# A change to a kernel

A Trainium2 kernel in raw Bass. Each change is traced through the code before it is run; then its result is given, and at the end why.

## The inputs

From the reference program:

~~~python
D_MODEL = 1024
BATCH = 1
SEQ = 256
DEPTH = 2
N_BRANCH = 4
BRANCH_W = 256
GM_GROUPS = 4
GM_CHUNK = 128
GM_GD = BRANCH_W // GM_GROUPS
POOL_WINDOWS = (2, 4, 8, 16)
POOL_GD = BRANCH_W // len(POOL_WINDOWS)
ATT_HEADS = 4
ATT_HD = BRANCH_W // ATT_HEADS
IDX_HEADS = 4
IDX_HD = 32
TOPK_MAX = 256
Q_BLOCK = 128
REL_BUCKETS = 32
REL_MAX_DIST = 128
CONV_K = 31
D_FF = 2816
EPS = 1e-6
IN_SIZES = (2 * BRANCH_W, BRANCH_W, BRANCH_W, BRANCH_W, BRANCH_W, IDX_HEADS * IDX_HD, IDX_HD, IDX_HEADS, 2 * BRANCH_W, N_BRANCH * D_MODEL)
IN_COLS = 2 * BRANCH_W + 4 * BRANCH_W + IDX_HEADS * IDX_HD + IDX_HD + IDX_HEADS + 2 * BRANCH_W + N_BRANCH * D_MODEL
HEAD_DIM = 64
ROPE_DIM = HEAD_DIM // 4
ROPE_THETA = 500000.0
NEG_INF = -1e30
RMS_EPS = 1e-6
NSA_HEADS = 4
NSA_CMP_LEN = 32
NSA_CMP_STRIDE = 16
NSA_CMP_HIDDEN = 128
NSA_SEL_LEN = 64
NSA_SEL_TOPK = 16
NSA_WINDOW = 512
NSA_FORCE_SCORE = 1e4
DIL_PATTERNS = ((128, 1), (512, 4), (2048, 16))
DIL_HEADS_PER_GROUP = 2
def setup_inputs(seed=0):
    out = dict(first_inputs(seed))
    for name, value in second_inputs(seed + 1).items():
        if name != "x":
            out[name + "_2"] = value
    return out
def setup_inputs(seed=0):
    import zlib
    import numpy as np
    out = dict(_drawn_inputs(seed))
    spreads = {}
    factors = {'gm_v_g': 3.156,
     'conv_b': 2.726,
     'conv_ln_b': 4.887,
     'ada_b_2': 5.201,
     'norm_g_2': 6.042,
     'nsa_cmp_pe_2': 8.0,
     'nsa_cmp_w1_2': 2.702,
     'fox_f_bias_2': 3.029}
    for name, (base, spread) in spreads.items():
        noise = np.random.default_rng([zlib.crc32(name.encode()), seed]).standard_normal(out[name].shape)
        drawn = base * np.exp(spread * noise) if base else spread * noise
        out[name] = jnp.asarray(drawn.astype(out[name].dtype))
    for name, factor in factors.items():
        out[name] = (out[name] * factor).astype(out[name].dtype)
    return out
~~~

## The kernel

This version passes the check below. Parts that the changes do not touch are left out, as marked.

~~~python
from contextlib import ExitStack
import numpy as np
import concourse.bass as bass
from concourse import mybir
F32 = mybir.dt.float32
F32R = mybir.dt.float32r
ALU = mybir.AluOpType
ACT = mybir.ActivationFunctionType
AX = mybir.AxisListType
P = 128
D = 1024
C = D // P
T = 256
FF = 2816
NF = FF // P
DEPTH = 2
RING = 3
UNITS = 33
LAYER_UNITS = 3 * UNITS
SLOT = 2096
# ... lines 21 to 29 left out
NQ_U, KV_U, VG_U, DQK_U, FQK_U, DV_U, FV_U, DVF_U, W1_U, GATES2, BR2, OUT2 = 0, 1, 2, 3, 6, 9, 10, 11, 12, 14, 26, 29
# ... lines 31 to 33 left out
COLS2 += [[(2962 + 256 * i, 256)] for i in range(12)]
V1_PRE1, V1_POST1, V1_PREM, V1_POSTM, V1_PRE2, V1_POST2, V1_PS, V1_CB, V1_LG, V1_LB, V1_DW, V1_N = 0, 8, 16, 24, 32, 40, 48, 50, 52, 54, 56, 118
V2_G, V2_B, V2_PE, V2_N = 0, 24, 96, 128
# ... lines 37 to 43 stand in the diff
ROPED = [0, 1, 3, 4, 5]
CHUNK2 = {"w0": 0, "w1": 1, "d2": 2, "f0": 3, "f1": 4, "f2": 5}
SIDE1 = {2: ["gm0"], 3: ["gm1"], 4: ["pool0"], 5: ["pool1"], 7: ["idx 0"], 8: ["idx 1"], 9: ["convh"],
         **{10 + j: [f"top {j}", f"tap {j}"] for j in range(8)},
         18: ["ln1", "qk 0"], 19: ["ln2", "qk 1"], 20: ["ln3", "tr 0"], 21: ["pv 0", "tr 1"], 22: ["pv 1"]}
# ... lines 49 to 51 left out
    def done(self, who, what):
        names = self.order.setdefault((who, self.section), {})
        assert what not in names, what
        names[what] = len(names) + 1
        self.newest[who] = what
        return 1
    def at(self, who, what, section=None):
        if self.known is None:
            return 1
        section = section or self.section
        value = self.known[(who, section)][what]
        for s, times in (("setup", 1), ("block1", DEPTH), ("block2", DEPTH), ("end", 1)):
            if s == section:
                break
            value += times * len(self.known.get((who, s), {}))
        if section == self.section and section.startswith("block"):
            return value + self.layer * len(self.known[(who, section)])
        return value + ((DEPTH - 1) * len(self.known[(who, section)]) if section.startswith("block") else 0)
# ... lines 70 to 73 left out
def window(ap, dims):
    return bass.AP(ap.tensor, ap.offset, [list(ap.ap[0])] + [list(d) for d in dims])
def program(nc, known, i, out):
    m = Counts(known)
    at, done = m.at, m.done
    with ExitStack() as ctx:
# ... lines 80 to 84 left out
        hi = sb("hi", [P, RING, SLOT], F32R)
        lo = sb("lo", [P, RING, SLOT], F32R)
        XT = sb("XT", [P, C, T])
        NH = sb("NH", [P, C, T], F32R)
        NL = sb("NL", [P, C, T], F32R)
        T8 = sb("T8", [P, C, T])
        BH = sb("BH", [P, 8, T], F32R)
        BL = sb("BL", [P, 8, T], F32R)
        arena = sb("arena", [P, 21700])
        used = {"shared": 0, "block1": 0, "block2": 0}
        def place(where, *shape):
            size = int(np.prod(shape))
            a = used[where] + (used["shared"] if where != "shared" else 0)
            used[where] += size
            assert used["shared"] + max(used["block1"], used["block2"]) <= 21700
            v = arena[:, a:a + size]
            if len(shape) == 2:
                v = v.rearrange("p (a b) -> p a b", b=shape[1])
            if len(shape) == 3:
                v = v.rearrange("p (a b c) -> p a b c", b=shape[1], c=shape[2])
            return v
        ident = place("shared", P)
# ... lines 107 to 110 left out
        eps = place("shared", 1)
        rms = place("shared", 3, T)
# ... lines 113 to 124 left out
        G = place("block1", 32, T)
        SA, HF = G[:, 0:2, :], G[:, 2:4, :]
# ... lines 127 to 148 left out
        ms = place("block1", 8)
# ... lines 150 to 161 left out
        NQ = place("block2", 2, T)
        KVC = place("block2", 16 + T)
        KSW = G2[:, 8, :]
        KSD = place("block2", 2, T)
        VSW = place("block2", 2, 140)
        DQK = place("block2", 6, T)
# ... lines 168 to 178 left out
        ROPE = place("block2", 2, T)
        SWAP = place("block2", P)
# ... lines 181 to 186 stand in the diff
        PC = place("block2", 8, 16)
        CMK = place("block2", 2, 16)
        CMB = place("block2", 2, 16)
        CN = place("block2", 3, 8)
        GT = place("block2", 2, 12)
# ... lines 192 to 197 stand in the diff
        tick = sb("tick", [P, 4])
        pool_tick = sb("pool_tick", [P, 2])
        ps = ctx.enter_context(nc.psum_tensor("ps", [P, 8, 512], F32))
# ... lines 201 to 207 left out
        hidden_hi = sem("hidden_hi")
        hidden_lo = sem("hidden_lo")
# ... lines 210 to 219 left out
        pe_done, act_done, dve_done, pool_done = sem("pe_done"), sem("act_done"), sem("dve_done"), sem("pool_done")
        sems = {"pe": pe_done, "act": act_done, "dve": dve_done, "pool": pool_done}
# ... lines 222 to 231 left out
        def _(sp):
# ... lines 233 to 251 left out
            def rows(w, k):
# ... lines 253 to 328 left out
        def _(pool):
# ... lines 330 to 335 left out
            def take_wait(k):
                nc.gpsimd.tensor_tensor(pool_tick[:, k:k + 1], eps, eps, ALU.mult)
            def load_rows(block, l):
                def rows(dst, src):
# ... lines 340 to 350 left out
            def ada(l, s):
                w = i["ada_w_2"][l].rearrange("(c p) n -> p c n", p=P)
                with pool.Fori(0, 9) as k:
# ... lines 354 to 358 left out
                    nc.gpsimd.tensor_tensor(ADW[1], ADW[1], spread(cond, 2, ADA[1][1]), ALU.mult).then_inc(ada_fold, 1)
                    for n, half in enumerate((4, 2)):
                        pool.wait_ge(ada_fold, 3 * a + n + 1)
                        nc.gpsimd.tensor_tensor(ADW[1][:, 0:half], ADW[1][:, 0:half], ADW[1][:, half:2 * half], ALU.add).then_inc(ada_fold, 1)
                    pool.wait_ge(ada_fold, 3 * a + 3)
                    pool.wait_ge(ada_out, a + 1)
                    nc.gpsimd.tensor_tensor(acc_ada[:, ADA_V:], ADW[1][:, 0], ADW[1][:, 1], ALU.add).then_inc(ada_sum[1], 1)
            def scale_group(p_tile, g, slot):
# ... lines 367 to 371 left out
                last.then_inc(pool_done, done("pool", f"p {g}"))
# ... lines 373 to 375 left out
            for block in (1, 2):
# ... lines 377 to 386 left out
                with pool.Fori(0, DEPTH) as l:
                    m.layer = l
                    pool.wait_ge(dve_done, at("dve", "gains"))
                    take_wait(0)
                    load_rows(block, DEPTH - 1)
                    if block == 1:
# ... lines 393 to 398 left out
                        nc.gpsimd.memset(CH[:, :, 0:30], 0.0).then_inc(pool_done, done("pool", "pads"))
                    else:
                        for k in range(2):
# ... lines 402 to 407 stand in the diff
                    for u in range(UNITS):
                        for work in (SIDE1 if block == 1 else SIDE2).get(u, ()):
                            if block == 1 and work[:2] == "qk":
                                scale_group(P1, int(work[3:]), int(work[3:]))
                            elif work == "qk d2":
# ... lines 413 to 417 left out
                        if block == 1 and u in (BR1 + 1, BR1 + 2):
                            k = u - BR1
                            pool.wait_ge(dve_done, at("dve", f"gated {k}"))
                            if k == 2:
                                pool.wait_ge(pool_done, at("pool", "sum 1"))
                            nc.gpsimd.tensor_tensor(T8[:, :, :], G[:, 0:8, :] if k == 1 else T8[:, :, :], G[:, 8 * k:8 * k + 8, :],
                                                    ALU.add).then_inc(pool_done, done("pool", f"sum {k}"))
                        if block == 2 and u == BR2 + 2:
                            pool.wait_ge(dve_done, at("dve", "gated 1"))
                            nc.gpsimd.tensor_tensor(T8[:, :, :], G2[:, 0:8, :], G2[:, 16:24, :],
                                                    ALU.add).then_inc(pool_done, done("pool", "sum 1"))
                    if block == 1:
                        pool.wait_ge(dve_done, at("dve", "xm 3"))
                        take_wait(1)
# ... lines 432 to 446 left out
        def _(act):
            def split_hi(block, l, q, s, pos=0):
# ... lines 449 to 451 left out
                for dst, src in split_pieces(block, pos, s, hi):
                    last = nc.scalar.activation(dst, src, ACT.Copy)
                last.then_inc(hi_ready, 1)
            def settle():
                act.wait_ge(act_done, at("act", m.newest["act"]))
            def unit_out(block, l, q, s):
# ... lines 458 to 464 stand in the diff
                        act.wait_ge(dve_done, at("dve", f"{x} {b}"))
                    nc.scalar.activation(T8[:, 2 * b:2 * b + 2, :], XT[:, 2 * b:2 * b + 2, :], ACT.Square)\
                        .then_inc(act_done, done("act", f"{name} sq{b}"))
                root(name, 3)
# ... lines 469 to 483 left out
            def post(name, block, l, before, q):
# ... lines 485 to 487 left out
                                         ACT.Square).then_inc(act_done, done("act", f"{name} sq{b}"))
                root(name, 3)
# ... lines 490 to 499 stand in the diff
                split_hi(block, l, b + 1, 0)
                silu(block, l, F, 1, b, 1, 1, 1)
                hidden_parts(F, 0)
                def body(i, more):
                    split_hi(block, l, b + i, 1)
                    silu(block, l, F, 2 * i, b + i - 1, 2, 2, 0)
                    if more is not None:
                        split_hi(block, l, b + i, 2, more)
# ... lines 508 to 513 stand in the diff
                    body(i, 0)
                body(NF // 2 - 1, -1)
                if not last_of_layer:
# ... lines 517 to 525 left out
            def turned_out(g):
                act.wait_ge(pe_done, at("pe", f"tr {g}"))
# ... lines 528 to 530 left out
            def heads_out(name, chunk):
                act.wait_ge(pe_done, at("pe", f"pv {name}"))
                nc.scalar.activation(BH[:, chunk, :], ps[:, 7, 0:T], ACT.Copy).then_inc(act_done, done("act", f"bh {chunk}"))
            def evac1(l, u):
                if u < BR1:
                    unit_out(1, l, 11 + u // 3, u % 3)
                bank = ps[:, u % 3, :]
                if u in (U_GATE, V_GATE):
                    ins = nc.scalar.activation((UT if u == U_GATE else VG)[:, :, :], bank.rearrange("p (a t) -> p a t", a=2), ACT.Gelu_apprx_tanh)
                elif u == POOL_U:
                    act.wait_ge(pool_done, at("pool", "pads"))
# ... lines 542 to 555 left out
            def side1(l, work):
                if work == "gm1":
                    act.wait_ge(dve_done, at("dve", "b0"))
                    nc.scalar.activation(BH[:, 0:2, :], BT, ACT.Copy).then_inc(act_done, done("act", "bh b0"))
                elif work == "pool1":
# ... lines 561 to 566 left out
                    nc.scalar.activation(BH[:, 2:4, :], BT, ACT.Copy).then_inc(act_done, done("act", "bh b1"))
                elif work[:3] == "idx":
# ... lines 569 to 571 left out
                    for h in range(4):
                        if h >= 2 or t:
                            act.wait_ge(dve_done, at("dve", f"score {t} {h - 2}" if h >= 2 else f"score 0 {h + 2}"))
                        nc.scalar.activation(REL[:, h % 2, 0:w], ps[:, 3 + h, 0:w], ACT.Relu, scale=32 ** -0.5)\
                            .then_inc(act_done, done("act", f"rel {t} {h}"))
                elif work == "ln1":
                    act.wait_ge(dve_done, at("dve", "xc"))
                    act.wait_ge(dve_done, at("dve", "bl b1"))
# ... lines 580 to 586 stand in the diff
                    act.wait_ge(dve_done, at("dve", "lnx"))
                    for c in range(2):
                        ins = nc.scalar.activation(BT[:, c, :], ACC[:, c, :], ACT.Silu, bias=vec[:, V1_LB + c:V1_LB + c + 1],
                                                   scale=vec[:, V1_LG + c:V1_LG + c + 1])
                    ins.then_inc(act_done, done("act", "b3"))
                    act.wait_ge(act_done, at("act", "b3"))
                    nc.scalar.activation(BH[:, 6:8, :], BT, ACT.Copy).then_inc(act_done, done("act", "bh b3"))
# ... lines 594 to 599 left out
            def evac2(l, u):
                if u < BR2 and u not in (W1_U, W1_U + 1):
                    unit_out(2, l, 11 + u // 3, u % 3)
                bank = ps[:, u % 3, :]
# ... lines 604 to 628 left out
            def side2(l, work):
                what, _, g = work.partition(" ")
                if work == "dup":
                    act.wait_ge(pe_done, at("pe", "dup"))
# ... lines 633 to 639 stand in the diff
                    act.wait_ge(act_done, at("act", "fabs"))
                    nc.scalar.activation(LE[:, :, 0:6], LE[:, :, 0:6], ACT.Exp, scale=-1.0).then_inc(act_done, done("act", "fexp"))
                    act.wait_ge(dve_done, at("dve", "fexp1"))
                    nc.scalar.activation(LE[:, :, 0:6], LE[:, :, 0:6], ACT.Ln).then_inc(act_done, done("act", "fln"))
                elif work == "fox":
                    act.wait_ge(pe_done, at("pe", "fox"))
                    nc.scalar.activation(CT, ps[:, 7, 0:16].rearrange("p (a b) -> p a b", a=2), ACT.Copy)
                    for k, b in enumerate((3, 4)):
                        nc.scalar.activation(CS[:, 2 * k:2 * k + 2, :], ps[:, b, :].rearrange("p (a t) -> p a t", a=2), ACT.Copy)
                    for k in range(2):
                        ins = nc.scalar.activation(CS[:, 4 + k, :], ps[:, 5 + k, 0:T], ACT.Copy)
# ... lines 651 to 659 stand in the diff
                    nc.scalar.activation(VC2[0:16], ps[0:16, 4, 384:448], ACT.Copy).then_inc(act_done, done("act", "w2"))
                elif work == "cqk":
                    act.wait_ge(dve_done, at("dve", "cnm"))
                    nc.scalar.activation(PC, PC, ACT.Exp, scale=0.125).then_inc(act_done, done("act", "cexp"))
                elif work == "ctr":
                    act.wait_ge(pe_done, at("pe", "ctr"))
# ... lines 666 to 668 left out
                elif what == "qk":
                    k = GROUPS2.index(g)
                    softmax_exp(P2, k, k % 3)
                    if g == "d2":
                        act.wait_ge(dve_done, at("dve", "dmax"))
                        nc.scalar.activation(DE[:, 0, :], DE[:, 0, :], ACT.Exp).then_inc(act_done, done("act", "dexp"))
# ... lines 675 to 678 left out
            def gated_parts():
                for b in range(4):
                    act.wait_ge(dve_done, at("dve", f"y {b}"))
                    nc.scalar.activation(NH[:, 2 * b:2 * b + 2, :], T8[:, 2 * b:2 * b + 2, :], ACT.Copy).then_inc(act_done, done("act", f"yh {b}"))
            m.section = "setup"
            act.wait_ge(pe_done, at("pe", "vec0"))
            nc.scalar.activation(vec0, ps[:, 0, 0:16], ACT.Copy).then_inc(act_done, done("act", "vec0"))
            act.wait_ge(act_done, at("act", "vec0"))
            nc.scalar.activation(cond, vec0[:, 0:8], ACT.Silu)
            act.wait_ge(pe_done, at("pe", "bias rows"))
            nc.scalar.activation(bias_rows.rearrange("p a b -> p (a b)")[0:4], ps[0:4, 1, :], ACT.Copy).then_inc(act_done, done("act", "bias rows"))
# ... lines 690 to 694 left out
            act.wait_ge(pool_done, at("pool", "eps"))
# ... lines 696 to 700 left out
            for block in (1, 2):
                m.section = f"block{block}"
                with act.Fori(0, DEPTH) as l:
# ... lines 704 to 706 left out
                    nc.scalar.activation(vec[:, 0:n], ps[:, 1, 0:n], ACT.Copy).then_inc(act_done, done("act", "vec"))
# ... lines 708 to 710 left out
                    F = ((block - 1) * DEPTH + l) * 2
# ... lines 712 to 742 left out
        def _(dve):
            def mine(what):
                dve.wait_ge(dve_done, at("dve", what))
            def settle():
                mine(m.newest["dve"])
            def take_wait():
                nc.vector.memset(tick[:, 0:1], 0.0)
            def split_lo(block, l, q, s, pos=0):
                dve.wait_ge(hi_ready, unit_number(block, l, 3 * q + s) + 1)
# ... lines 752 to 767 stand in the diff
                inverse_root(name, ps[:, bank, 0:T], EPS, rms[:, 1, :], rms[:, 0, :], rms[:, 2, :])
            def pre(name, gain, shift):
                def scaled(c):
                    nc.vector.scalar_tensor_tensor(out=T8[:, c, :], in0=XT[:, c, :], scalar=gain[:, c:c + 1], in1=rms[:, 1, :],
                                                   op0=ALU.mult, op1=ALU.mult).then_inc(dve_done, done("dve", f"{name} n{c}"))
                scaled(0)
                for c in range(C):
# ... lines 775 to 777 left out
                    part = NH[:, c, :].bitcast(F32)
# ... lines 779 to 784 left out
            def post(name, gain, x):
# ... lines 786 to 792 left out
                for b in range(4):
# ... lines 794 to 797 left out
                    nc.vector.tensor_tensor(pair, pair, T8[:, 2 * b:2 * b + 2, :], ALU.add).then_inc(dve_done, done("dve", f"{x} {b}"))
                mine(x + " 3")
            def gated_add(gate, x, l, before, q):
                for c in range(C):
# ... lines 802 to 809 left out
                    ins = nc.vector.scalar_tensor_tensor(out=XT[:, c, :], in0=ps[:, 4 + c // 2, T * (c % 2):T * (c % 2) + T],
                                                         scalar=gate[:, c:c + 1], in1=XT[:, c, :], op0=ALU.mult, op1=ALU.add)
# ... lines 812 to 814 left out
            def gate_times_up(F, f, bank, par):
                dve.wait_ge(silu_ready, NF * F + f + 1)
# ... lines 817 to 826 stand in the diff
                    if c == 0:
                        ins = nc.vector.tensor_scalar(acc_ada[:, 0:ADA_V], ADW[0][:, c, :], cond[:, 0:1], None, ALU.mult)
                    else:
                        dve.wait_ge(ada_step, 7 * a + c)
                        ins = nc.vector.scalar_tensor_tensor(out=acc_ada[:, 0:ADA_V], in0=ADW[0][:, c, :], scalar=cond[:, c:c + 1],
                                                             in1=acc_ada[:, 0:ADA_V], op0=ALU.mult, op1=ALU.add)
                    ins.then_inc(ada_step if c < C - 1 else ada_sum[0], 1)
            def ffn(block, l, b, F, last_of_layer, half):
# ... lines 835 to 839 left out
                def body(i, more):
# ... lines 841 to 846 left out
                    if more != -1 and block == 1:
                        ada_column(a)
                    split_lo(block, l, b + i, 2)
# ... lines 850 to 856 stand in the diff
                body(NF // 2 - 1, -1)
                if not last_of_layer:
                    split_lo(block, l, b + 11, 1, b * 3 + UNITS + 1)
            def negated_logits(p_tile, g, slot, masks, by_head=None):
                dve.wait_ge(pe_done, at("pe", f"qk {g}"))
                if by_head is None:
                    take_wait()
                else:
# ... lines 865 to 868 left out
                    take_wait()
# ... lines 870 to 876 left out
            def factor(g, gate=None):
                dve.wait_ge(act_done, at("act", f"exp {g}"))
                if gate is None:
                    nc.vector.reciprocal(FAC[:, g, :], DEN[:, g, :]).then_inc(dve_done, done("dve", f"factor {g}"))
                else:
                    nc.vector.reciprocal(FAC[:, g, :], DEN[:, g, :]).then_inc(dve_done, done("dve", f"recip {g}"))
# ... lines 883 to 893 left out
            def side1(l, work):
                what, _, g = work.partition(" ")
                if work == "gm0":
                    dve.wait_ge(act_done, at("act", f"ev {V_GATE}"))
                    take_wait()
# ... lines 899 to 920 left out
                elif work == "pool0":
# ... lines 922 to 928 left out
                    for k, W in enumerate((A, B)):
                        rows = slice(64 * k, 64 * k + 64)
# ... lines 931 to 986 left out
                elif work == "ln1":
                    dve.wait_ge(pe_done, at("pe", "lnmean"))
                    nc.vector.tensor_tensor(ACC, ACC, spread(ps[:, 5, 0:T], 1, 2), ALU.subtract).then_inc(dve_done, done("dve", "xc"))
                elif work == "ln2":
                    mean_square("ln", 6)
                    nc.vector.tensor_tensor(ACC, ACC, spread(rms[:, 1, :], 1, 2), ALU.mult).then_inc(dve_done, done("dve", "lnx"))
# ... lines 993 to 1000 left out
            def side2(l, work):
                what, _, g = work.partition(" ")
                if work[:4] == "rope":
# ... lines 1004 to 1013 left out
                    else:
                        dst = NQ if u == NQ_U else DQK[:, 2 * (u - DQK_U):2 * (u - DQK_U) + 2, :]
                        ins = nc.vector.tensor_tensor(dst, RT[:, 0], RT[:, 1], ALU.add)
                    ins.then_inc(dve_done, done("dve", f"rope {u}"))
                    mine(f"rope {u}")
                elif work == "ke":
                    dve.wait_ge(pool_done, at("pool", "pads"))
# ... lines 1021 to 1027 stand in the diff
                    dve.wait_ge(act_done, at("act", "fexp"))
                    nc.vector.tensor_scalar(LE[:, :, 0:6], LE[:, :, 0:6], 1.0, None, ALU.add).then_inc(dve_done, done("dve", "fexp1"))
                    nc.vector.tensor_scalar(FL[:, :, 0:6], LF[:, :, 0:6], 0.0, -8.0, ALU.min, ALU.mult).then_inc(dve_done, done("dve", "fmin"))
# ... lines 1031 to 1038 left out
                elif work == "cqk":
                    dve.wait_ge(pe_done, at("pe", "cqk"))
# ... lines 1041 to 1047 left out
                    nc.vector.tensor_tensor(PC, PC, spread(CN[:, 0, :], 2, 16), ALU.subtract).then_inc(dve_done, done("dve", "cnm"))
# ... lines 1049 to 1054 left out
                    nc.vector.tensor_reduce(CN[:, 1, :], PC, AX.X, ALU.add).then_inc(dve_done, done("dve", "csum"))
# ... lines 1056 to 1058 left out
                    nc.vector.reciprocal(CN[:, 2, :], CN[:, 1, :]).then_inc(dve_done, done("dve", "crec"))
                    mine("crec")
                    nc.vector.tensor_tensor(window(CN[:, 2, :], [[4, 2], [2, 2], [1, 2]]), window(CN[:, 2, :], [[4, 2], [2, 2], [1, 2]]),
                                            window(GT[:, 0, :], [[3, 2], [6, 2], [12, 2]]), ALU.mult).then_inc(dve_done, done("dve", "cfac"))
                    mine("cfac")
                    nc.vector.tensor_tensor(PC, PC, spread(CN[:, 2, :], 2, 16), ALU.mult).then_inc(dve_done, done("dve", "pc"))
# ... lines 1065 to 1132 left out
            for block in (1, 2):
                m.section = f"block{block}"
                with dve.Fori(0, DEPTH) as l:
# ... lines 1136 to 1159 left out
                    F = ((block - 1) * DEPTH + l) * 2
# ... lines 1161 to 1206 left out
        def _(pe):
            def take_wait():
                nc.tensor.matmul(ps[:, 3, 0:1], zero[:, 0:P], zero[:, 0:1], start=True, stop=True)
            def ready(block, l, q, s):
                pe.wait_ge(lo_ready, unit_number(block, l, 3 * q + s) + 4)
            def three(dst, wh, wl, xh, xl, start, stop, weights_still=True, skip=False):
                pairs = ((wh, xh), (wh, xl), (wl, xh)) if weights_still else ((xh, wh), (xh, wl), (xl, wh))
                for k, (a, b) in enumerate(pairs):
                    last = nc.tensor.matmul(dst, a, b, start=start and k == 0, stop=stop and k == 2, skip_group_check=skip)
                return last
# ... lines 1217 to 1245 left out
            def ffn(block, l, b, F, name, half):
                for k in range(4):
                    nc.tensor.matmul(ps[:, 4 + k, :], zero[:, 0:P], zero[:, P:640], start=True, stop=False, skip_group_check=True)
                def gate_up(q, s, bank, f):
                    ready(block, l, q, s)
                    if not isinstance(f, int) or f >= 2:
                        pe.wait_ge(hidden_ready, NF * F + f - 1)
                    if isinstance(f, int) and f == 0:
                        first_channels(name, ps[:, bank, :], s).then_inc(unit_used, 1)
                        return
                    channels(ps[:, bank, 0:T], s, T, 0)
                    channels(ps[:, bank, T:2 * T], s, T, P).then_inc(unit_used, 1)
                def down(q, s, i, final):
                    ready(block, l, q, s)
                    pe.wait_ge(hidden_lo, NF * F + 2 * i + 2)
                    for n in range(2 * C):
# ... lines 1262 to 1268 stand in the diff
                def body(i, ada):
                    if ada:
# ... lines 1271 to 1287 left out
            def scores(g, q, k, free):
                if free is not None:
                    pe.wait_ge(*free)
                for e in range(2):
                    rows = slice(64 * e, 64 * e + 64)
                    for t, (o, w) in enumerate(SPAN):
                        last = nc.tensor.matmul(ps[:, 3 + e, o:o + w], q[rows, P * t:P * t + P], k[rows, 0:w], start=True, stop=True)
                last.then_inc(pe_done, done("pe", f"qk {g}"))
            def turned(p_tile, g, slot, free):
                pe.wait_ge(pool_done, at("pool", f"p {g}"))
# ... lines 1298 to 1302 left out
                last.then_inc(pe_done, done("pe", f"tr {g}"))
            def values(g, v, first, last_one, free):
# ... lines 1305 to 1307 left out
                for e in range(2):
                    rows = slice(64 * e, 64 * e + 64)
                    nc.tensor.matmul(ps[rows, 7, 0:T], v(0, e), PT[:, e, 0:T], start=first, stop=False, skip_group_check=True)
                    last = nc.tensor.matmul(ps[rows, 7, P:T], v(1, e), PT[:, e, T:CAUSAL], start=False, stop=last_one, skip_group_check=True)
                last.then_inc(pe_done, done("pe", f"pv {g}"))
            def unit1(l, u):
                q, s = 11 + u // 3, u % 3
                ready(1, l, q, s)
                bank = ps[:, u % 3, :]
# ... lines 1317 to 1359 left out
            def side1(l, work):
# ... lines 1361 to 1373 left out
                elif work == "pool1":
                    pe.wait_ge(dve_done, at("dve", "pd"))
                    take_wait()
                    for k in range(4):
                        rows = slice(64 * (k % 2), 64 * (k % 2) + 64)
# ... lines 1379 to 1381 left out
                elif what == "idx":
# ... lines 1383 to 1385 left out
                    for h in range(4):
                        rows = slice(32 * h, 32 * h + 32)
# ... lines 1388 to 1410 left out
            def unit2(l, u):
                q, s = 11 + u // 3, u % 3
                ready(2, l, q, s)
                bank = ps[:, u % 3, :]
                if 3 <= u < BR2:
                    before = u - 2 if u == W1_U else u - 3
                    pe.wait_ge(act_done, at("act", "hid" if before in (W1_U, W1_U + 1) else f"ev {before}"))
# ... lines 1418 to 1420 left out
                elif u in (DV_U, FV_U):
                    for t in range(2):
                        last = tokens(bank[:, T * t:T * t + T], s, T, 0, T, t)
                elif u == DVF_U:
                    tokens(bank[:, 0:262], s, 262, 0, 262, 0)
                    last = tokens(ps[:, 6, 0:262], s, 262, 0, 262, 1)
# ... lines 1427 to 1440 stand in the diff
                    channels(bank[:, 0:T], s, T, 0)
                    last = channels(bank[:, T:2 * T], s, T, P)
# ... lines 1443 to 1453 left out
            def side2(l, work):
# ... lines 1455 to 1468 left out
                elif work == "fox":
# ... lines 1470 to 1475 left out
                    for h in range(6):
                        b, o = ((3, 0), (3, T), (4, 0), (4, T), (5, 0), (6, 0))[h]
# ... lines 1478 to 1485 stand in the diff
                    pe.wait_ge(act_done, at("act", "w2"))
                    for e in range(2):
                        rows = slice(64 * e, 64 * e + 64)
# ... lines 1489 to 1492 left out
                    last.then_inc(pe_done, done("pe", "cqk"))
                elif work == "ctr":
# ... lines 1495 to 1501 left out
                    last.then_inc(pe_done, done("pe", "ctr"))
# ... lines 1503 to 1509 left out
                elif what == "qk":
                    k, j = GROUPS2.index(g), int(g[1])
                    qk = {"d": lambda: (DQK[:, j, :], DQK[:, 3 + j, :]), "s": lambda: (NQ[:, j, :], KSD[:, 0, :]),
# ... lines 1513 to 1528 left out
            nc.tensor.transpose(ps[:, 0, 0:16], vrow[0:16, :], ident[0:16, 0:16]).then_inc(pe_done, done("pe", "vec0"))
# ... lines 1530 to 1549 left out
            for block in (1, 2):
                m.section = f"block{block}"
                with pe.Fori(0, DEPTH) as l:
# ... lines 1553 to 1557 left out
                    F = ((block - 1) * DEPTH + l) * 2
# ... lines 1559 to 1614 left out
    both = np.concatenate([half, half], 1)
# ... lines 1616 to 1626 left out
    ins = {n: nc.dram_tensor(f"in_{n}", s, mybir.dt.float32, kind="ExternalInput").ap() for n, s in shapes.items()}
# ... lines 1628 to 1640 left out
~~~

## The check

Each version is built for the chip and then run in the instruction-level simulator with its race detector on. The run must end, and the outputs must be finite and agree with the reference within bounds. A version can fail by a data race, a semaphore race, a deadlock, NaN or inf, wrong values, a read of memory that it has not written, or a refusal by the build. The simulator fills memory that was never written with NaN and refuses most reads of bytes that still belong to an earlier tile.

## Change 1, to the kernel above

~~~diff
--- before.py
+++ after.py
@@ -37,7 +37,7 @@
 GROUPS2 = ["d0", "d1", "d2", "s0", "w0", "s1", "w1", "f0", "f1", "f2"]
 SIDE2 = {1: ["rope0"], 2: ["rope1"], 3: ["dup"], 4: ["rope3"], 5: ["rope4"], 6: ["rope5"],
          7: ["qk d0"], 8: ["qk d1", "ke"], 9: ["qk d2"], 11: ["lf"], 12: ["fox", "tr d0"], 13: ["pv d0", "tr d1", "hid"],
-         14: ["pv d1", "tr d2", "w2"], 15: ["pv d2", "cqk"], 16: ["ctr", "qk s0"], 17: ["tr s0", "qk w0"],
+         14: ["pv d1", "tr d2", "hidt"], 15: ["w2", "pv d2", "cqk"], 16: ["ctr", "qk s0"], 17: ["tr s0", "qk w0"],
          18: ["cpv 0", "pv s0", "tr w0", "qk s1"], 19: ["pv w0", "tr s1", "qk w1"],
          20: ["cpv 1", "pv s1", "tr w1", "qk f0"], 21: ["pv w1", "tr f0", "qk f1"],
          22: ["pv f0", "tr f1", "qk f2"], 23: ["pv f1", "tr f2"], 24: ["pv f2"]}
@@ -181,6 +181,7 @@
         DUP = place("block2", 2, P)
         KE = G2[:, 6:8, :]
         W2 = place("block2", 192)
+        HT = place("block2", P)
         HID = place("block2", 2, 16)
         KC2 = place("block2", 16)
         VC2 = place("block2", 64)
@@ -192,6 +193,7 @@
         FB = place("block2", 8)
         DE = place("block2", 3, 12)
         D4 = place("block2", 3, 4)
+        KEH, KEL = (v[:, 4:8, :].rearrange("p a t -> p (a t)").rearrange("p (j n) -> p j n", n=32) for v in (BH, BL))
         Z = T8[:, 0:4, :].rearrange("p (r a) t -> p r a t", r=2)
         RT = T8[:, 4:8, :].rearrange("p (r a) t -> p r a t", r=2)
         zero = sb("zero", [P, 640], mybir.dt.bfloat16)
@@ -402,6 +404,8 @@
                             small(W2[:, 64 * k:64 * k + 64], i["nsa_cmp_w2_2"][l, 0])
                         small(W2[:, 128:192], i["nsa_cmp_w2_2"][l, 1])
                         small(FB[:, 0:6], i["fox_f_bias_2"][l].partition_broadcast(P))
+                        for part in (KEH, KEL):
+                            nc.gpsimd.tensor_copy(part, window(zero[:, 0:1], [[0, 32], [0, 32]]))
                         nc.gpsimd.memset(KVC[:, T:T + 16], 0.0).then_inc(pool_done, done("pool", "pads"))
                     if block == 1:
                         ada(l, 0)
@@ -458,7 +462,9 @@
                 act.wait_ge(unit_used, unit_number(block, l, 3 * q + s) + 4)
             def root(name, bank):
                 act.wait_ge(pe_done, at("pe", name + " stat"))
-                nc.scalar.activation(rms[:, 0, :], ps[:, bank, 0:T], ACT.Sqrt, bias=eps).then_inc(act_done, done("act", name + " root"))
+                nc.scalar.activation(rms[:, 0, :], ps[:, bank, 0:T], ACT.Ln, bias=eps).then_inc(act_done, done("act", name + " log"))
+                act.wait_ge(act_done, at("act", name + " log"))
+                nc.scalar.activation(rms[:, 0, :], rms[:, 0, :], ACT.Exp, scale=-0.5).then_inc(act_done, done("act", name + " root"))
             def squares(name, x):
                 for b in range(4):
                     if x:
@@ -490,10 +496,10 @@
             def silu(block, l, F, f, q, s, bank, par):
                 unit_out(block, l, q, s)
                 nc.scalar.activation(SA[:, par, :], ps[:, bank, 0:T], ACT.Silu).then_inc(silu_ready, 1)
-            def hidden_parts(F, f):
+            def hidden_parts(F, f, place=0):
                 for k in range(2):
                     act.wait_ge(hidden_ready, NF * F + f + k + 1)
-                    nc.scalar.activation(BH[:, k, :], HF[:, k, :], ACT.Copy).then_inc(hidden_hi, 1)
+                    nc.scalar.activation(BH[:, place + k, :], HF[:, k, :], ACT.Copy).then_inc(hidden_hi, 1)
             def ffn(block, l, b, F, last_of_layer):
                 split_hi(block, l, b, 2)
                 silu(block, l, F, 0, b, 0, 0, 0)
@@ -508,6 +514,9 @@
                     silu(block, l, F, 2 * i + 1, b + i, 0, 0, 1)
                     if more is not None and not (last_of_layer and more == -1):
                         split_hi(block, l, b + i + 1, 0, 0 if more != -1 else b * 3 + UNITS)
+                    if more == -1:
+                        hidden_parts(F, 2 * i, 2)
+                        return
                     unit_out(block, l, b + i, 1)
                     hidden_parts(F, 2 * i)
                 with act.Fori(1, NF // 2 - 1) as i:
@@ -580,7 +589,9 @@
                     nc.scalar.activation(BT, ACC, ACT.Square).then_inc(act_done, done("act", "xcsq"))
                 elif work == "gm0":
                     act.wait_ge(dve_done, at("dve", "gm ms"))
-                    nc.scalar.activation(ms[:, 2:4], ms[:, 0:2], ACT.Sqrt).then_inc(act_done, done("act", "gm root"))
+                    nc.scalar.activation(ms[:, 2:4], ms[:, 0:2], ACT.Ln).then_inc(act_done, done("act", "gm log"))
+                    act.wait_ge(act_done, at("act", "gm log"))
+                    nc.scalar.activation(ms[:, 2:4], ms[:, 2:4], ACT.Exp, scale=-0.5).then_inc(act_done, done("act", "gm root"))
                 elif work == "ln2":
                     root("ln", 6)
                 elif work == "ln3":
@@ -633,7 +644,12 @@
                     nc.scalar.activation(KSD, ps[:, 3, :].rearrange("p (a t) -> p a t", a=2), ACT.Copy).then_inc(act_done, done("act", "ksd"))
                 elif work == "ke":
                     act.wait_ge(dve_done, at("dve", "ke"))
-                    nc.scalar.activation(BH[:, 6:8, :], KE, ACT.Copy).then_inc(act_done, done("act", "keh"))
+                    act.wait_ge(pool_done, at("pool", "pads"))
+                    for kv in range(2):
+                        rows = slice(64 * kv, 64 * kv + 64)
+                        ins = nc.scalar.activation(KEH[rows, :, 16 * kv:16 * kv + 16], KE[rows].rearrange("p a t -> p (a t)")
+                                                   .rearrange("p (j n) -> p j n", n=16), ACT.Copy)
+                    ins.then_inc(act_done, done("act", "keh"))
                 elif work == "lf":
                     act.wait_ge(dve_done, at("dve", "fx"))
                     nc.scalar.activation(LE[:, :, 0:6], LF[:, :, 0:6], ACT.Abs).then_inc(act_done, done("act", "fabs"))
@@ -651,9 +667,10 @@
                     ins.then_inc(act_done, done("act", "cs"))
                 elif work == "hid":
                     unit_out(2, l, 11 + (W1_U + 1) // 3, (W1_U + 1) % 3)
-                    for kv in range(2):
-                        ins = nc.scalar.activation(HID[:, kv, :], ps[:, kv, 0:16], ACT.Silu)
-                    ins.then_inc(act_done, done("act", "hid"))
+                    nc.scalar.activation(HT[0:32], ps[0:32, 0, 0:P], ACT.Silu).then_inc(act_done, done("act", "hid"))
+                elif work == "hidt":
+                    act.wait_ge(pe_done, at("pe", "hidt"))
+                    nc.scalar.activation(HID.rearrange("p a b -> p (a b)"), ps[:, 3, 448:480], ACT.Copy).then_inc(act_done, done("act", "hidt"))
                 elif work == "w2":
                     act.wait_ge(pe_done, at("pe", "w2"))
                     nc.scalar.activation(KC2, ps[:, 3, 384:400], ACT.Copy)
@@ -752,16 +769,14 @@
                 for (dst, src), (part, _) in zip(split_pieces(block, pos, s, lo), split_pieces(block, pos, s, hi)):
                     last = nc.vector.tensor_tensor(dst, src, part.bitcast(F32), ALU.subtract)
                 last.then_inc(lo_ready, 1)
-            def inverse_root(name, v, plus, r, root, step):
+            def inverse_root(name, v, plus, r, first, step):
                 dve.wait_ge(act_done, at("act", name + " root"))
-                nc.vector.reciprocal(r, root).then_inc(dve_done, done("dve", name + " recip"))
-                mine(name + " recip")
-                nc.vector.scalar_tensor_tensor(out=step, in0=v, scalar=plus, in1=r, op0=ALU.add, op1=ALU.mult).then_inc(dve_done, done("dve", name + " vr"))
+                nc.vector.scalar_tensor_tensor(out=step, in0=v, scalar=plus, in1=first, op0=ALU.add, op1=ALU.mult).then_inc(dve_done, done("dve", name + " vr"))
                 mine(name + " vr")
-                nc.vector.scalar_tensor_tensor(out=step, in0=step, scalar=-0.5, in1=r, op0=ALU.mult, op1=ALU.mult)\
+                nc.vector.scalar_tensor_tensor(out=step, in0=step, scalar=-0.5, in1=first, op0=ALU.mult, op1=ALU.mult)\
                     .then_inc(dve_done, done("dve", name + " vrr"))
                 mine(name + " vrr")
-                nc.vector.scalar_tensor_tensor(out=r, in0=step, scalar=1.5, in1=r, op0=ALU.add, op1=ALU.mult)\
+                nc.vector.scalar_tensor_tensor(out=r, in0=step, scalar=1.5, in1=first, op0=ALU.add, op1=ALU.mult)\
                     .then_inc(dve_done, done("dve", name + " rstd"))
                 mine(name + " rstd")
             def mean_square(name, bank=3):
@@ -817,10 +832,10 @@
                 if not isinstance(f, int) or f >= 2:
                     dve.wait_ge(hidden_lo, NF * F + f - 1)
                 nc.vector.tensor_tensor(HF[:, par, :], SA[:, par, :], ps[:, bank, T:2 * T], ALU.mult).then_inc(hidden_ready, 1)
-            def hidden_parts(F, f):
+            def hidden_parts(F, f, place=0):
                 for k in range(2):
                     dve.wait_ge(hidden_hi, NF * F + f + k + 1)
-                    nc.vector.tensor_tensor(BL[:, k, :], HF[:, k, :], BH[:, k, :].bitcast(F32), ALU.subtract).then_inc(hidden_lo, 1)
+                    nc.vector.tensor_tensor(BL[:, place + k, :], HF[:, k, :], BH[:, place + k, :].bitcast(F32), ALU.subtract).then_inc(hidden_lo, 1)
             def ada_column(a):
                 dve.wait_ge(ada_in[0], 16 * (a + 1))
                 for c in range(C):
@@ -850,7 +865,7 @@
                     gate_times_up(F, 2 * i + 1, 0, 1)
                     if not (last_of_layer and more == -1):
                         split_lo(block, l, b + i + 1, 0)
-                    hidden_parts(F, 2 * i)
+                    hidden_parts(F, 2 * i, 2 if more == -1 else 0)
                 body(1, 0)
                 with dve.Fori(2, NF // 2 - 1) as i:
                     body(i, 0)
@@ -1021,7 +1036,11 @@
                     nc.vector.tensor_tensor(window(KE, [[16, 32], [1, 16]]), window(KVC, [[1, 32], [16, 16]]), window(vec[:, V2_PE:V2_N], [[1, 32], [0, 16]]), ALU.add)\
                         .then_inc(dve_done, done("dve", "ke"))
                     dve.wait_ge(act_done, at("act", "keh"))
-                    nc.vector.tensor_tensor(BL[:, 6:8, :], KE, BH[:, 6:8, :].bitcast(F32), ALU.subtract).then_inc(dve_done, done("dve", "kel"))
+                    for kv in range(2):
+                        rows, cols_ = slice(64 * kv, 64 * kv + 64), slice(16 * kv, 16 * kv + 16)
+                        last = nc.vector.tensor_tensor(KEL[rows, :, cols_], KE[rows].rearrange("p a t -> p (a t)").rearrange("p (j n) -> p j n", n=16),
+                                                       KEH[rows, :, cols_].bitcast(F32), ALU.subtract)
+                    last.then_inc(dve_done, done("dve", "kel"))
                 elif work == "lf":
                     dve.wait_ge(act_done, at("act", f"ev {DVF_U}"))
                     nc.vector.tensor_tensor(LF[:, :, 0:6], FL[:, :, 0:6], spread(FB[:, 0:6], 1, 2), ALU.add).then_inc(dve_done, done("dve", "fx"))
@@ -1262,7 +1281,7 @@
                         k, j = (n // 2, n % 2) if final else (n % C, n // C)
                         o = 1024 * j + P * k
                         last = three(ps[:, 4 + k // 2, T * (k % 2):T * (k % 2) + T], hi[:, s, o:o + P], lo[:, s, o:o + P],
-                                     BH[:, j, :], BL[:, j, :], False, final and j == 1, skip=True)
+                                     BH[:, j + 2 * final, :], BL[:, j + 2 * final, :], False, final and j == 1, skip=True)
                         if final and n % 4 == 3 and n < 15:
                             last.then_inc(pe_done, done("pe", f"{name} down {n // 4}"))
                     last.then_inc(unit_used, 1)
@@ -1427,14 +1446,10 @@
                 elif u in (W1_U, W1_U + 1):
                     if u == W1_U:
                         pe.wait_ge(dve_done, at("dve", "kel"))
-                    keys = [v[:, 6:8, :].rearrange("p a t -> p (a t)") for v in (BH, BL)]
                     for j in range(16):
-                        for kv in range(2):
-                            rows = slice(64 * kv, 64 * kv + 64)
-                            o = 16 * (16 * (u - W1_U) + j)
-                            last = three(ps[:, kv, 0:16], hi[rows, s, P * j:P * j + P], lo[rows, s, P * j:P * j + P],
-                                         keys[0][rows, o:o + 16], keys[1][rows, o:o + 16],
-                                         u == W1_U and j == 0, u == W1_U + 1 and j == 15, skip=True)
+                        k = 16 * (u - W1_U) + j
+                        last = three(ps[0:32, 0, 0:P], hi[:, s, P * j:P * j + P], lo[:, s, P * j:P * j + P], KEH[:, k, :], KEL[:, k, :],
+                                     k == 0, k == 31, False, skip=True)
                 elif u == 0:
                     last = first_channels("prem", bank, s)
                 elif u < BR2:
@@ -1478,8 +1493,12 @@
                         nc.tensor.matmul(ps[:, b, o:o + T], LFB[:, h, 0, :], tri, start=True, stop=False)
                         last = nc.tensor.matmul(ps[:, b, o + P:o + T], LFB[:, h, 1, :], up, start=False, stop=True)
                     last.then_inc(pe_done, done("pe", "fox"))
+                elif work == "hidt":
+                    pe.wait_ge(act_done, at("act", "hid"))
+                    take_wait()
+                    nc.tensor.transpose(ps[:, 3, 448:480], HT[0:32, :], ident[0:32, 0:32]).then_inc(pe_done, done("pe", "hidt"))
                 elif work == "w2":
-                    pe.wait_ge(act_done, at("act", "hid"))
+                    pe.wait_ge(act_done, at("act", "hidt"))
                     nc.tensor.matmul(ps[:, 3, 384:400], W2[:, 0:P], HID[:, 0, :], start=True, stop=True)
                     nc.tensor.matmul(ps[0:16, 4, 384:448], HID[:, 1, :], W2[:, P:192], start=True, stop=True).then_inc(pe_done, done("pe", "w2"))
                 elif work == "cqk":
~~~

### Trace

1. The diff, in order:
   - SIDE2: "hidt" takes the place of "w2" at u=14, and "w2" leads u=15.
   - Arena: HT adds 128 words to block2. KEH and KEL are [P,32,32] views of BH and BL chunks 4 to 7.
   - Pool: zero fill of KEH and KEL before "pads".
   - ACT `root` and "gm0": Ln, then Exp with scale -0.5. DVE `inverse_root` loses its reciprocal.
   - FFN: the last hidden pair moves to BH and BL chunks 2 and 3, and one `unit_out` goes from ACT.
   - "ke": scattered writes into KEH and KEL.
   - W1 units: one accumulation in ps[0:32,0,0:128]. "hid" writes HT, "hidt" transposes it into bank 3 columns 448:480, and ACT copies that to HID.

2. View shapes. `v[:, 4:8, :]` is 4*256 = 1024 elements, which is 32*32. The fill source `window(zero[:, 0:1], [[0, 32], [0, 32]])` gives [P,32,32] from bf16 zeros in SBUF. Pool may read and write SBUF, so the operands are legal. The `zero` memset is left out, but PE reads `zero` in `take_wait`. Pool has passed `at("dve", "gains")` by then, and the lines joining "gains" to PE's "vec" are only partly printed.

3. Does the fill hit BH or BL bytes still being read? Chunks 4 and 5 hold f1 and f2 for the previous layer's branch units, and block 1 puts b3 in chunks 6 and 7. Those matmuls precede the output FFN on PE, and DVE reaches the next layer's "gains" only after that FFN's post. The Trainium skill states that matmuls complete in program order. The first FFN writes chunks 0,1 and 2,3 only, so the zeros survive until "ke".

4. Who completes each half of KEH? ACT at "ke" waits "ke" and "pads", then writes rows 0:64 columns 0:16 and rows 64:128 columns 16:32. The other two quarters keep Pool's zeros. The two copies precede the "pads" memset on Pool's queue. The Trainium skill calls that queue strict FIFO per Q7 core, and the memset's increment needs all eight cores, each of which has passed its share of the copies. DVE's "ke" also waits "pads", then "keh", before writing KEL. PE waits "kel". Every byte read is written and ordered.
   Later writers: heads_out for f1 (chunk 4) waits `pv f1` at u=23, after W1 at u=12 and 13 on PE. This closes.

5. W1 arithmetic. With `False` for weights_still, the pairs are (KEH, hi), (KEH, lo), (KEL, hi). The stationary operand is [128,32], the moving one [128,128], and the output [32,128], which fits one bank. For k=0, 15, 16 and 31 the weights are at P*j with j=0, 15, 0, 15. KE's flat order is (position 32, block 16), and the old offset `o = 16*(16*(u-W1_U)+j)` is exactly KEH index k. Output rows 0:16 get only weight rows 0:64 and rows 16:32 only weight rows 64:128, through the zeros. The start flag falls on k=0's first product and stop on k=31's third, so one group covers both units.

6. Bank 0 reuse. u=12 waits `ev 10`, which follows ev 9, the old holder of bank 0. u=13 adds to bank 0 and no longer touches bank 1. u=14 uses bank 2. u=15 takes bank 0 and waits "hid"; u=16 takes bank 1 and waits "hid" too. "hid" waits `unit_out` for unit 13 before reading ps[0:32,0,0:P], so no read overlaps the accumulation.

7. Transpose. HT[0:32] is [32,128], the identity 32x32, and the output [128,32]. Column 16*kv+n equals HID's flattened (kv,n). Rows 32:128 of HT are never read. `take_wait` overwrites ps[:,3,0:1]: is something live there? Bank 3 last held fox results from u=12, read by ACT before "cs". "hid" comes later on ACT, and PE waits "hid" first. Scores return to bank 3 with "qk s0" at u=16. The bank used by `turned` is left out; in the old code w2 already shared bank 3 at this unit. DVE's last reads of bank 3 before this (score logits) belong to qk d2, before fox wrote.

8. Sync through u=15. PE at 14: pv d1, tr d2, hidt (needs ACT "hid" from u=13). ACT at 14: pv d1, tr d2, hidt (needs PE hidt). PE at 15: w2 waits ACT "hidt" and writes bank 3 columns 384:400, so ACT's read of 448:480 is finished. ACT w2 waits PE w2, and PE cqk waits ACT w2. ACT's list for u=15 has w2 first, so there is no cycle. DVE and Pool print no branch for "hidt"; parts of their chains are left out.

9. FFN, last trip i=10: ACT copies f=20,21 to BH[2:4], DVE writes BL[2:4], and `down` with final true reads j+2. `down` for i=9 reads f=18,19 in chunks 0,1 with final false, giving j+0. The removed `unit_out(b+10,1)` protected chunks 0,1 from down 9's reads; chunks 2,3 have no such reader. HF reuse is still held by `hidden_lo` in gate_times_up.
   For i=9 and earlier the wait remains, since it stands after the early return.

10. Did that `unit_out` also guard ring slot 1, where unit b+11,1 is split next? Down 9 is unit (b+10,1), slot 1. The waits inside split_hi and after `if not last_of_layer` are left out. evac1 skips `unit_out` for u>=BR1 while splitting must go on, and unit_used counts start three ahead (`unit_number + 4`), which fits a wait for the unit three back. That points to a separate ring wait, but it is not printed, so this place stays open.

11. BH[2:4] in neighbouring phases. In block 1, "bh b1" follows pool work on units after the FFN. In block 2, chunk 2 waits `pv d2`. The second FFN's write waits `hidden_ready`, whose gate matmuls follow the branch reads on PE. This closes.

12. Inverse root. Exp(-0.5*Ln(v+eps)) is v^-1/2, the new `first`. The Newton lines form -0.5*(v+eps)*first^2 + 1.5, times first, into r. mean_square passes rms[:,0,:] as that start, written by ACT. ACT waits on "log" before Exp reads it. The next Ln into rms[:,0,:] needs a fresh stat, which needs results DVE computes after "rstd". The gm call is left out; ms has 8 columns, four pairs, so a distinct start pair fits. No printed line waits on a removed " recip" name.

13. Space. The arena is fixed at 21700 words with its own assertion. Block2 grows by 128 and the total cannot be formed.

14. The riskiest new access is PE's read of KEH's zero quarters, closed by `pe.wait_ge(dve_done, at("dve", "kel"))` over "keh" and "pads". Open points are slot 1's ring wait and the arena total. Nothing printed fails, so a pass is forecast.

Verdict before the run: it passes the check (chance of passing: 77 in 100).

### Result

The version passed the check.

## Why change 1 passed

A near version failed with a data race:

~~~text
RaceCondition: Serialization hazard (Pool instruction with Q7 core 4 reading SBUF partitions 64-79 then Pool instruction with Q7 core 0 reading SBUF partitions 64-79): the earlier instruction is Pool instruction #308 and engine Pool is only synchronized with Pool instructions through #298 when the current instruction issues; two Q7 cores both reading, or both writing, the same 16 SBUF partitions at the same time can corrupt data and hang the Pool engine (seen on trn2 hardware). Make the Pool engine wait for the earlier instruction's completion before it issues the current one.
Earlier instruction:
[cut]
~~~

From that version to this one (the hunks that bear on the fault; 9 others are left out):

~~~diff
--- before.py
+++ after.py
@@ -406,7 +406,5 @@
                         small(FB[:, 0:6], i["fox_f_bias_2"][l].partition_broadcast(P))
                         for part in (KEH, KEL):
-                            for kv in range(2):
-                                nc.gpsimd.tensor_copy(part[64 * kv:64 * kv + 64, :, 16 * (1 - kv):16 * (1 - kv) + 16],
-                                                      window(zero[64 * kv:64 * kv + 64, 0:1], [[0, 32], [0, 16]]))
+                            nc.gpsimd.tensor_copy(part, window(zero[:, 0:1], [[0, 32], [0, 32]]))
                         nc.gpsimd.memset(KVC[:, T:T + 16], 0.0).then_inc(pool_done, done("pool", "pads"))
                     if block == 1:
~~~

The riskiest place is the new Pool fill of `KEH` and `KEL`. The message states the rule: two Q7 cores must not both read the same 16 partitions unless Pool waits for the earlier instruction's completion. Cores count from the operand's start partition.

In the near version, the `kv = 1` copy read `zero[64 * kv:64 * kv + 64, 0:1]`, which starts at 64, so core 0 served partitions 64-79. An earlier instruction starting at 0 had core 4 on the same partitions. The cut message leaves #308 unidentified. The `kv = 0` copy covers only cores 0 to 3, so it cannot be the earlier one. Likely it is `take_wait(0)`, which reads `eps` on all 128 partitions. Pool was synchronized only through #298.

Now `nc.gpsimd.tensor_copy(part, window(zero[:, 0:1], [[0, 32], [0, 32]]))` starts at 0 and spans 128 partitions. Core k always has 16k to 16k+15, the same split as `take_wait` and the `KVC` memset, so no pair of cores meets.

The full-width fill also covers the live quarters. ACT waits for `pads` and overwrites them, DVE waits for `keh`, and PE waits for `kel`. The skill's per-core FIFO lets the memset's completion stand for both copies.

The trace in hindsight. Step 4 holds: the zero quarters are ordered through `pads`, `keh` and `kel`. The trace never asked how Q7 cores divide an operand by its start partition. Step 2 closed the fill on memory legality, and step 4's per-core argument holds. Steps 2, 3, 7, 8, 10, 12 and 13 leaned partly on left-out lines. The pass settles, for the simulator, the ring-slot doubt of step 10, the `zero` and `gains` chain of steps 2 and 3, the choice of start pair in step 12, and the arena total of step 13. None of this was run on a chip.

To carry over. When a change adds a Pool instruction, check the start partition of each operand against Pool instructions not yet waited for: where two operands cover the same 16 partitions, different starts can put different Q7 cores on them, which is a hazard if both read or both write, while operands that all start at 0 keep the split unchanged.
